# A change to a kernel

A Trainium2 kernel in raw Bass. Each change is traced through the code before it is run; then its result is given, and at the end why.

## The inputs

From the reference program:

~~~python
D_MODEL = 1024
BATCH = 1
SEQ = 512
DEPTH = 2
DEC_BATCH = 8
DEC_SEQ = 1
PAST_LEN = 2048
PAGE_SIZE = 128
N_HEADS = 8
N_KV_HEADS = 2
KV_GROUP = N_HEADS // N_KV_HEADS
ATTN_WIDTH = D_MODEL // 2
HEAD_DIM = ATTN_WIDTH // N_HEADS
ROPE_THETA = 500000.0
N_IDX_HEADS = 8
IDX_DIM = 64
TOPK_MAX = 256
Q_BLOCK = 128
POOL_WINDOWS = (2, 4, 8, 16)
N_POOL_GROUPS = len(POOL_WINDOWS)
POOL_WIDTH = D_MODEL - ATTN_WIDTH
POOL_GROUP_DIM = POOL_WIDTH // N_POOL_GROUPS
POOL_BUF = max(POOL_WINDOWS) - 1
D_FF = 2816
CONV_WIDTH = 3
RMS_EPS = 1e-6
SPLIT_SIZES = (ATTN_WIDTH, N_KV_HEADS * HEAD_DIM, N_KV_HEADS * HEAD_DIM,
               N_IDX_HEADS * IDX_DIM, IDX_DIM, N_IDX_HEADS, POOL_WIDTH)
IN_WIDTH = sum(SPLIT_SIZES)
kernel_name = "hymba_dsa_pool_convffn_step"
_drawn_inputs = setup_inputs
def setup_inputs(seed: int = 0) -> dict:
    key = jax.random.key(seed)
    ks = jax.random.split(key, 24)
    n_pages = PAST_LEN // PAGE_SIZE
    n_phys = (DEC_BATCH * n_pages * 5) // 4
    f32 = jnp.float32
    nrm = lambda k, shape, s=1.0: jax.random.normal(k, shape, f32) * s
    gain = lambda k: 1.0 + 0.05 * jax.random.normal(k, (DEPTH, D_MODEL), f32)
    page_table = jax.random.permutation(ks[7], n_phys)[:DEC_BATCH * n_pages].reshape(DEC_BATCH, n_pages).astype(jnp.int32)
    return {
        'x_prompt': nrm(ks[0], (BATCH, SEQ, D_MODEL)),
        'x_sample': nrm(ks[1], (DEC_BATCH, DEC_SEQ, D_MODEL)),
        'cache_k': nrm(ks[2], (DEPTH, n_phys, PAGE_SIZE, N_KV_HEADS, HEAD_DIM)),
        'cache_v': nrm(ks[3], (DEPTH, n_phys, PAGE_SIZE, N_KV_HEADS, HEAD_DIM)),
        'cache_idx_k': nrm(ks[4], (DEPTH, n_phys, PAGE_SIZE, IDX_DIM)),
        'state_pool': nrm(ks[5], (DEPTH, DEC_BATCH, POOL_BUF, POOL_WIDTH)),
        'state_conv': nrm(ks[6], (DEPTH, DEC_BATCH, CONV_WIDTH - 1, D_FF)),
        'page_table': page_table,
        'g_pre_mix': gain(ks[8]),
        'w_in': nrm(ks[9], (DEPTH, D_MODEL, IN_WIDTH), D_MODEL ** -0.5),
        'w_pool': nrm(ks[10], (DEPTH, N_POOL_GROUPS, POOL_GROUP_DIM, POOL_GROUP_DIM), POOL_GROUP_DIM ** -0.5),
        'pool_scale': 1.0 + 0.1 * nrm(ks[11], (DEPTH, POOL_WIDTH)),
        'w_out': nrm(ks[12], (DEPTH, D_MODEL, D_MODEL), D_MODEL ** -0.5),
        'g_post_mix': gain(ks[13]),
        'g_pre_ffn': gain(ks[14]),
        'w_gate': nrm(ks[15], (DEPTH, D_MODEL, D_FF), D_MODEL ** -0.5),
        'w_val': nrm(ks[16], (DEPTH, D_MODEL, D_FF), D_MODEL ** -0.5),
        'conv_w': nrm(ks[17], (DEPTH, CONV_WIDTH, D_FF), 0.5),
        'conv_b': nrm(ks[18], (DEPTH, D_FF), 0.02),
        'w_down': nrm(ks[19], (DEPTH, D_FF, D_MODEL), D_FF ** -0.5),
        'g_post_ffn': gain(ks[20]),
    }
def setup_inputs(seed=0):
    import zlib
    import numpy as np
    out = dict(_drawn_inputs(seed))
    spreads = {}
    factors = {'conv_b': 2.801}
    for name, (base, spread) in spreads.items():
        noise = np.random.default_rng([zlib.crc32(name.encode()), seed]).standard_normal(out[name].shape)
        drawn = base * np.exp(spread * noise) if base else spread * noise
        out[name] = __import__('jax').numpy.asarray(drawn.astype(out[name].dtype))
    for name, factor in factors.items():
        out[name] = (out[name] * factor).astype(out[name].dtype)
    return out
~~~

## The kernel

This version passes the check below. Parts that the changes do not touch are left out, as marked.

~~~python
from contextlib import ExitStack
import numpy as np
import concourse.bass as bass
# ... lines 4 to 9 stand in the diff
AX = mybir.AxisListType
P = 128
D_MODEL, SEQ, DEPTH, NB = 1024, 512, 2, 8
PAST, PAGE = 2048, 128
N_PHYS = 160
N_HEADS, HD = 8, 64
TOPK_P, TOPK_S = 128, 256
WINDOWS = (2, 4, 8, 16)
POOL_BUF = 15
D_FF = 2816
# ... lines 20 to 22 left out
KD = D_MODEL // P
NF = D_FF // P
TOK = SEQ + NB
HT = TOK // 2
NT = SEQ // P
NPG = PAST // PAGE
NPP = NPG // 2
KVW = 328
NEG = -3.0e38
TAKEN = -3.3e38
KEYS_BEFORE = {1: 0, 2: 256, 3: 640}
KEYS_ALL = 1152
# ... lines 35 to 43 left out
def constants():
    c = np.zeros((P, NCONST), np.float32)
    def put(name, a, rows=P):
        lo, hi = CO[name]
# ... lines 48 to 91 left out
    lo, hi = CO["bits"]
# ... lines 93 to 96 left out
QI_T, XP_T, Q_T, PM_T, WO_T, GV_T = 0, 4, 8, 12, 16, 24
DN_T = GV_T + 2 * NF
TILES = DN_T + KD
EVAC_DN = GV_T
EVACS = EVAC_DN + KD
C_WO, C_GV = 8, 12
C_DN = C_GV + NF
# ... lines 104 to 113 stand in the diff
        def __init__(self, name, per):
            self.sem, self.per = ctx.enter_context(nc.semaphore(name)), per
        def __call__(self, rnd, n):
            return self.sem, rnd * self.per + n
    class Steps(Signal):
# ... lines 119 to 123 left out
        def last(self):
            return self(self.rnd, self.n)
# ... lines 126 to 133 stand in the diff
            return C[0:rows, lo:hi]
        ident, ones = const("ident"), const("ones")
        xT = sb("xT", [P, KD, TOK])
        hT = sb("hT", [P, KD, TOK])
        moR = sb("moR", [P, KD * TOK])
        mo = moR[:, :].rearrange("p (k t) -> p k t", k=KD)
        yR = sb("yR", [P, NF * TOK])
        yT = yR[:, :].rearrange("p (k t) -> p k t", k=NF)
        W = sb("W", [P, 2, NF * P])
# ... lines 143 to 147 left out
        NAT = sb("NAT", [P, 5, KVW])
        kid = sb("kid", [P, 5, 2, HD])
        kT = sb("kT", [P, TOK])
        kiT = sb("kiT", [P, TOK])
        WI = sb("WI", [P, 5, 8])
        QQ = sb("QQ", [P, 8 * TOK])
# ... lines 154 to 160 stand in the diff
        ix = SQ0[0:16, 0:256].rearrange("p (w b i) -> p w b i", w=2, b=NB)
        ixf = SQ0[0:16, 256:384].rearrange("p (b i) -> p b i", b=NB)
# ... lines 163 to 169 stand in the diff
        gpm = sb("gpm", [P, KD])
        SUM = TS
        SEL = sb("SEL", [P, 3 * KEYS_ALL])
        SCT, WK, NOT = (SEL[:, i * KEYS_ALL:(i + 1) * KEYS_ALL] for i in range(3))
        M8 = sb("M8", [P, 2, 8])
        XPb = sb("XPb", [P, 4, POOL_BUF + SEQ])
        XS = sb("XS", [P, 4, NB])
        G = SEL[:, 0:2 * 522].rearrange("p (a t) -> p a t", a=2)
# ... lines 178 to 183 stand in the diff
        IK = yR[:, 0:64 * P].rearrange("p (j d) -> p j d", j=64)
        KG = yR[:, 0:16 * P].rearrange("p (j d) -> p j d", j=16)
        VG = yR[:, 2048:4096].rearrange("p (j d) -> p j d", j=16)
        KTS = yR[:, 4096:6144].rearrange("p (j d) -> p j d", j=16)
# ... lines 188 to 218 left out
        ps = ctx.enter_context(nc.psum_tensor("ps", [P, 8, 512], F32))
        def main(g):
            return ps[:, 2 * (g % 2):2 * (g % 2) + 2, 0:HT]
        def halves(ap):
            return ap.rearrange("p (f t) -> p f t", f=2)
        const_in = Signal("const_in", 0)
# ... lines 225 to 230 stand in the diff
        prep_ev = Signal("prep_ev", 4)
        x_ready = Signal("x_ready", 16)
        sq_ready = Signal("sq_ready", 16)
        sq_used = Signal("sq_used", 4 * (KD - 1))
        col_mm = Signal("col_mm", 4)
        col_var = Signal("col_var", 8)
        col_root = Signal("col_root", 4)
# ... lines 238 to 244 stand in the diff
        kid_ready = Signal("kid_ready", 1)
        kt_mm = Signal("kt_mm", 3)
        kt_ev = Signal("kt_ev", 4)
        tile_done = Signal("tile_done", TILES)
        evac = Signal("evac", EVACS)
        val_used = Signal("val_used", NF)
# ... lines 251 to 307 left out
        gate_ev = Signal("gate_ev", NF)
        conv_done = Signal("conv_done", NF)
        gelu_done = Signal("gelu_done", NF)
# ... lines 311 to 317 stand in the diff
        dve_step = Steps("dve_step", 231)
        passed = {e.engine: Signal(f"passed{i}", 0) for i, e in
                  enumerate((nc.sync, nc.gpsimd, nc.tensor, nc.scalar, nc.vector))}
        ffn_step = Steps("ffn_step", 5)
        pool_step = Signal("pool_step", 1)
        def gain(a, k):
            return V[:, 8 * a + k:8 * a + k + 1]
        G_PRE_MIX, G_POST_MIX, G_PRE_FFN, G_POST_FFN = range(4)
        def wslot(c):
            return W[:, c % 2, :]
# ... lines 328 to 331 left out
        def wait_alone(eng, sem, value):
            eng.wait_ge(sem, value)
            eng.sem_inc(passed[eng.engine].sem, 1)
# ... lines 335 to 337 left out
        def _(sp):
            sp.dma_start(C[:, :], A["consts"]).then_inc(const_in.sem, 16)
            sp.dma_start(PT[:, :, :].rearrange("p b j -> p (b j)"),
                         A["page_table"].rearrange("b j -> (b j)").partition_broadcast(P)).then_inc(const_in.sem, 16)
            sp.dma_start(x_rows, A["x_prompt"][0].rearrange("(t p) d -> p t d", p=P)).then_inc(x_in.sem, 16)
            sp.dma_start(xs_rows, A["x_sample"][:, 0, :]).then_inc(x_in.sem, 16)
            def layer(l):
                w_in = A["w_in"][l].rearrange("(k p) n -> p k n", p=P)
                def load(c):
                    s = w_in_slot[c % 2].sem
# ... lines 348 to 355 left out
                    elif c < 7:
                        for u in range(2):
                            for n in range(2):
                                c0 = Q0 + 256 * n + HD * (2 * (c - 5) + u)
                                d = P * u + HD * n
                                sp.dma_start(pair_w(c)[:, :, d:d + HD], w_in[:, :, c0:c0 + HD]).then_inc(s, 16)
# ... lines 362 to 383 left out
                sp.dma_start(v[102:124, :], A["conv_b"][l].rearrange("(k p) -> k p", p=P)).then_inc(vec_in.sem, 16)
                sp.dma_start(state_rows[0:NB * POOL_BUF, :], A["state_pool"][l].rearrange("b r c -> (b r) c")
                             ).then_inc(vec_in.sem, 16)
                sp.dma_start(conv_rows, A["state_conv"][l].rearrange("b j f -> (b j) f")).then_inc(vec_in.sem, 16)
                wait_alone(sp, *tile_done(l, 0))
# ... lines 389 to 392 left out
                for c in (3, 4):
                    wait_alone(sp, *tile_done(l, 2 * (c - 2)))
                    load(c)
                wait_alone(sp, *nat_ready(l, 1))
                for t, name in ((0, "prompt"), (4, "sample")):
# ... lines 398 to 405 left out
                    at = (lambda a, b: src[:, :, a:b]) if t == 0 else (lambda a, b: src[:, a:b])
                    sp.dma_start(kvd[0], at(0, 128)).then_inc(out_sync.sem, 16)
                    sp.dma_start(kvd[1], at(200, 328)).then_inc(out_sync.sem, 16)
                    sp.dma_start(kid_d, at(128, 192)).then_inc(out_sync.sem, 16)
                for c in (5, 6, 7):
                    wait_alone(sp, *tile_done(l, 2 * (c - 2)))
                    load(c)
                wait_alone(sp, *tile_done(l, PM_T))
                load(8)
                sp.dma_start(O["new_pool_sample"][l, :, 0:14, :], A["state_pool"][l, :, 1:15, :]
                             ).then_inc(out_sync.sem, 16)
                sp.dma_start(O["new_conv_sample"][l, :, 0, :], A["state_conv"][l, :, 1, :]
                             ).then_inc(out_sync.sem, 16)
                wait_alone(sp, *pout_ev(l, 1))
                sp.dma_start(O["new_pool_prompt"][l, 0], POUT[0:15, :]).then_inc(out_sync.sem, 16)
                sp.dma_start(O["new_pool_sample"][l, :, 14, :], POUT2[:, :]).then_inc(out_sync.sem, 16)
                wait_alone(sp, *tile_done(l, WO_T))
                load(9)
# ... lines 424 to 451 stand in the diff
                wait_alone(sp, *y_ev(0, 2 * t + 2))
                sp.dma_start(O["y_prompt"][0, t * P:(t + 1) * P, :], x_rows[:, t, :]).then_inc(y_out.sem, 16)
# ... lines 454 to 460 stand in the diff
            k_rows = A["cache_k"].rearrange("l n r h d -> (l n r) (h d)")
            v_rows = A["cache_v"].rearrange("l n r h d -> (l n r) (h d)")
            gp.wait_ge(tables.sem, 3)
            gp.wait_ge(x_turned.sem, KD)
            def cos_part(l, j):
                wait_alone(gp, *evac(l, Q_T - 4 + j + 1))
# ... lines 467 to 469 left out
            def add_updates(l, at):
                for k in range(KD):
                    wait_alone(gp, *upd(l, at + k + 1))
                    nc.gpsimd.tensor_tensor(xT[:, k, :], xT[:, k, :], mo[:, k, :], ALU.add
                                            ).then_inc(x_ready.sem, 1)
            def layer(l):
                wait_alone(gp, *tile_done(l, 0))
# ... lines 477 to 484 left out
                for j in range(4):
                    wait_alone(gp, *evac(l, XP_T + j + 1))
# ... lines 487 to 527 left out
        def _(pe):
            mm, turn = nc.tensor.matmul, nc.tensor.transpose
# ... lines 530 to 539 left out
            def token_sums(l, n):
                pe.wait_ge(*sq_used(l, (KD - 1) * (n + 1)))
# ... lines 542 to 545 left out
            def along_tokens(l, n):
                pe.wait_ge(*col_ready(l, n + 1))
                for t in range(5):
                    a, b = t * P, min(t * P + P, TOK)
                    for f in range(2):
                        lo, hi = max(a, f * HT), min(b, (f + 1) * HT)
                        if lo < hi:
                            last = mm(ps[:, 4 + f, lo - f * HT:hi - f * HT], rcol[0:b - a, t:t + 1].broadcast_to([b - a, P]),
                                      ident[0:b - a, lo - a:hi - a], start=True, stop=True)
                last.then_inc(row_mm.sem, 1)
            def arrived(l, c):
                pe.wait_ge(*w_in_slot[c % 2](l, 16 * dmas_before(c)))
            def product(g, lhsT, rhs, nk, extras=None, before=None):
                for k in range(nk):
                    if before:
                        before(k)
                    for f in range(2):
                        last = mm(ps[:, 2 * (g % 2) + f, 0:HT], lhsT(k), rhs[:, k, f * HT:(f + 1) * HT],
                                  start=(k == 0), stop=(k == nk - 1))
                    if extras and k % 2 == 1 and k < nk - 1:
                        extras.pop(0)()
# ... lines 567 to 572 stand in the diff
                turn(ps[:, 7, 0:124], vec_rows[0:124, :], ident[0:124, 0:124])
                rows = NB * POOL_BUF
# ... lines 575 to 582 left out
                for t in range(5):
                    m, bank = (P, t) if t < NT else (NB, 6)
                    pe.wait_ge(*(evac(l, 0) if t < NT else prep_ev(l, 4)))
                    for k in range(KD):
                        if t == 0:
                            pe.wait_ge(*h_ready(l, k + 1))
# ... lines 589 to 597 left out
                def partner(j):
                    pe.wait_ge(*evac(l, (QI_T if j < 4 else Q_T - 4) + j + 1))
# ... lines 600 to 610 left out
                for j in range(4):
                    if j % 2 == 0:
                        arrived(l, 1 + j // 2)
                    pe.wait_ge(*(kv_ev(l, 2 + 2 * j) if j < 2 else evac(l, j - 1)))
# ... lines 615 to 811 left out
                pe.wait_ge(*o_ev(l, NT))
                pe.wait_ge(*so_ev(l, 2))
                pe.wait_ge(*qk_used(l, UNITS))
                for m in range(KD):
                    if m % 2 == 0:
                        arrived(l, C_WO + m // 2)
                    if m >= 2:
                        pe.wait_ge(*evac(l, WO_T + m - 1))
# ... lines 820 to 860 stand in the diff
                layer(l)
            for n in range(10):
                t, half = divmod(n, 2)
                m = P if t < NT else NB
                if n == 0:
                    pe.wait_ge(*x_ready(DEPTH, KD))
# ... lines 867 to 872 left out
        def _(act):
            def copy(out, in_):
                return nc.scalar.activation(out, in_, ACT.Copy)
            for k in range(KD):
# ... lines 877 to 879 left out
                copy(xT[:, k, SEQ:TOK], ps[:, b + 1, 0:NB]).then_inc(x_ready.sem, 1)
            def roots(l, n):
                act.wait_ge(*col_var(l, 2 * n + 2))
                nc.scalar.activation(rcol[:, :], rcol[:, :], ACT.Sqrt).then_inc(col_root.sem, 1)
# ... lines 884 to 908 stand in the diff
                roots(l, 0)
                act.wait_ge(*col_ready(l, 1))
                act.wait_ge(*out_sync(l, 0))
# ... lines 912 to 918 left out
                def q_copy(j, g):
                    act.wait_ge(*tile_done(l, g + 1))
# ... lines 921 to 923 left out
                    copy(halves(QZ[:, j % 2, :]), main(g)).then_inc(evac.sem, 1)
# ... lines 925 to 931 left out
                copy(kiT[:, 0:SEQ], ps[:, 4, :]).then_inc(kt_ev.sem, 1)
                act.wait_ge(*kt_mm(l, 2))
                copy(kT[:, 0:SEQ], ps[:, 5, :]).then_inc(kt_ev.sem, 1)
                act.wait_ge(*kt_mm(l, 3))
                copy(kiT[:, SEQ:TOK], ps[:, 7, 0:NB]).then_inc(kt_ev.sem, 1)
                copy(kT[:, SEQ:TOK], ps[:, 7, 8:8 + NB]).then_inc(kt_ev.sem, 1)
# ... lines 938 to 948 left out
                lo, hi = slice(0, 64), slice(64, 128)
# ... lines 950 to 952 left out
                copy(low[:, 0], qiT[lo, :, SEQ:TOK]).then_inc(qib_ev.sem, 1)
# ... lines 954 to 983 left out
                copy(qb[lo, :, 0:4].rearrange("p b j -> p j b"), qT[lo, :, SEQ:TOK]).then_inc(qib_ev.sem, 1)
                copy(qb[hi, :, 4:8].rearrange("p b j -> p j b"), qT[hi, :, SEQ:TOK]).then_inc(qib_ev.sem, 1)
# ... lines 986 to 993 left out
                def probs_copied(i):
# ... lines 995 to 998 left out
                    copy(ART[:, i % 2, 0:n], ps[:, 4 + i % 2, 0:n]).then_inc(pt_ev.sem, 1)
# ... lines 1000 to 1013 left out
                for q in range(4):
                    act.wait_ge(*ks_mm(l, q + 1))
                    copy(KTS[:, 4 * q:4 * q + 4, :].rearrange("p j d -> p (j d)"), ps[:, 3, :]).then_inc(ks_ev.sem, 1)
                act.wait_ge(*qs_mm(l, 1))
                copy(sc2[:, :], ps[:, 3, 0:P]).then_inc(qs_ev.sem, 1)
                act.wait_ge(*qs_mm(l, 3))
                copy(SA[:, 0:256], ps[0:64, 3, P:3 * P]).then_inc(qs_ev.sem, 1)
# ... lines 1021 to 1024 left out
                copy(pT2[:, :, :].rearrange("p t c -> p (t c)"), ps[:, 3, 0:P]).then_inc(sp_ev.sem, 1)
                copy(pn[:, :], ps[0:8, 3, P:P + 64]).then_inc(sp_ev.sem, 1)
                act.wait_ge(*so_mm(l, 1))
                for n in range(2):
# ... lines 1029 to 1038 stand in the diff
                    act.wait_ge(*conv_done(l, i + 1))
                    if not first:
                        act.wait_ge(*val_used(l, i - 1))
                    nc.scalar.activation(GE[:, u, :], CV[:, u, :], ACT.Gelu_apprx_tanh).then_inc(gelu_done.sem, 1)
                    act.wait_ge(*co_mm(l, i + 1))
# ... lines 1044 to 1056 stand in the diff
            for n in range(10):
                t, half = divmod(n, 2)
                act.wait_ge(y_mm.sem, n + 1)
                dst = x_rows[:, t, :] if t < NT else xs_rows
                m = P if t < NT else NB
                copy(dst[0:m, 512 * half:512 * half + 512], ps[0:m, n % 4, :]).then_inc(y_ev.sem, 1)
# ... lines 1063 to 1070 stand in the diff
            nc.vector.memset(rcol[:, :], 1.0)
            dve.wait_ge(const_in.sem, 32)
            for g in range(2):
                r = slice(64 * g, 64 * g + 64)
                ts(idxI[r, :, :], PT[r, :, g:NPG:2], 64.0, const("row64")[r], ALU.mult, ALU.add
# ... lines 1076 to 1087 stand in the diff
                    ts(rcol[0:r, c], ps[0:r, 4, 300:305][:, c], 1.0 / D_MODEL, EPS, ALU.mult, ALU.add
# ... lines 1089 to 1096 stand in the diff
                    stt(halves(mo[:, k, :]), halves(mo[:, k, :]), gain(a, k), ps[:, 4:6, 0:HT], ALU.mult, ALU.mult
                        ).then_inc(upd.sem, 1)
            def layer(l):
                st = dve_step
                st.begin(l)
# ... lines 1102 to 1107 stand in the diff
                st.add(tt(cosR, const("cosT"), rstd[:, :], ALU.mult))
                st.add(tt(sinR, const("sinT"), rstd[:, :], ALU.mult))
# ... lines 1110 to 1118 left out
                then_wait(tt(r4[3], x1, s, ALU.mult))
                tt(x1, r4[0], r4[1], ALU.subtract)
                tt(x2, r4[2], r4[3], ALU.add).then_inc(nat_ready.sem, 1)
                ts(WI[:, :, :], NAT[:, :, 192:200], 8 ** -0.5, None, ALU.mult).then_inc(nat_ready.sem, 1)
# ... lines 1123 to 1125 left out
                def rope(j):
# ... lines 1127 to 1129 left out
                    if j < 4:
                        dve.wait_ge(*evac(l, QI_T + j + 1))
                        tt(QC[:, j % 2, :], QZ[:, j % 2, :], cosR, ALU.mult).then_inc(qc_ready.sem, 1)
                    dve.wait_ge(*rot_mm(l, j + 1))
                    tt(halves(TS[:, :]), ps[:, 6:8, 0:HT], halves(sinR), ALU.mult).then_inc(rot_used.sem, 1)
                    dve.wait_ge(*rot_used(l, j + 1))
                    dve.wait_ge(*qc_ready(l, j + 1))
                    tt(dst, TS[:, :], QC[:, j % 2, :], ALU.add).then_inc(rope_done.sem, 1)
# ... lines 1138 to 1150 left out
                def best(t, r):
                    lo, n = KEYS_BEFORE[t], P * (t + 1)
# ... lines 1153 to 1155 left out
                def taken(t, r):
                    lo, n = KEYS_BEFORE[t], P * (t + 1)
# ... lines 1158 to 1160 left out
                def chosen(t):
                    lo, n = KEYS_BEFORE[t], P * (t + 1)
# ... lines 1163 to 1286 left out
                def pick_e():
                    dve.wait_ge(*list_ev(l, 1))
                    then_wait(stt(ixf[:, :, :], ix[:, 0], float(PAGE), ix[:, 1], ALU.mult, ALU.add))
# ... lines 1290 to 1322 left out
                then_wait(tt(tmp8[:, :], ps[0:64, 3, 400:408], const("diag", 64), ALU.mult))
# ... lines 1324 to 1326 left out
                then_wait(stt(SA[:, 255:256], snegc, NEG, SA[:, 255:256], ALU.mult, ALU.add))
                nc.vector.tensor_reduce(sm[:, 0:1], SA[:, :], AX.X, ALU.max, negate=True).then_inc(ss_ready.sem, 1)
                dve.wait_ge(*se_ready(l, 1))
                then_wait(nc.vector.reciprocal(sm[:, 2:3], sm[:, 1:2]))
                ts(PA[:, :], PA[:, :], sm[:, 2:3], None, ALU.mult).then_inc(sp_ready.sem, 1)
# ... lines 1332 to 1345 stand in the diff
                        (lambda at: V[:, bass.ds(i + at, 1)])
                    w0, w1, w2, bias = (col(a) for a in (36, 36 + NF, 36 + 2 * NF, 102))
# ... lines 1348 to 1353 stand in the diff
                    else:
                        dve.wait_ge(*conv_done(l, i - 1))
                        dve.wait_ge(*co_mm(l, i - 1))
                    tt(halves(G[:, u, 2:522]), main(0), halves(rstd[:, :]), ALU.mult).then_inc(gate_ev.sem, 1)
                    dve.wait_ge(*gate_ev(l, i + 1))
                    if not first:
                        dve.wait_ge(*gelu_done(l, i - 1))
                    fs.add(ts(cv[:, 0:SEQ], g[:, 0:SEQ], w0, bias, ALU.mult, ALU.add))
                    fs.add(ts(cv[:, SEQ:TOK], cs[:, :, 0], w0, bias, ALU.mult, ALU.add))
                    dve.wait_ge(*fs.last())
                    fs.add(stt(cv[:, 0:SEQ], g[:, 1:SEQ + 1], w1, cv[:, 0:SEQ], ALU.mult, ALU.add))
# ... lines 1365 to 1370 stand in the diff
                    fs.end()
                    dve.wait_ge(*tile_done(l, i * 2 + (GV_T + 2)))
# ... lines 1373 to 1384 stand in the diff
    "y_prompt": (1, SEQ, D_MODEL), "y_sample": (NB, 1, D_MODEL),
    "new_k_prompt": (DEPTH, 1, SEQ, 2, HD), "new_v_prompt": (DEPTH, 1, SEQ, 2, HD),
    "new_ik_prompt": (DEPTH, 1, SEQ, HD), "new_pool_prompt": (DEPTH, 1, POOL_BUF, 512),
# ... lines 1388 to 1392 left out
def kernel(**inputs):
# ... lines 1394 to 1398 left out
    A = {n[3:]: nc.dram_tensor(n, a.shape, mybir.dt.from_np(a.dtype), kind="ExternalInput").ap()
         for n, a in arrays.items()}
    O = {n: nc.dram_tensor(f"out_{n}", s, F32, kind="ExternalOutput").ap() for n, s in _SHAPES.items()}
# ... lines 1402 to 1405 left out
~~~

## The check

Each version is built for the chip and then run in the instruction-level simulator with its race detector on. The run must end, and the outputs must be finite and agree with the reference within bounds. A version can fail by a data race, a semaphore race, a deadlock, NaN or inf, wrong values, a read of memory that it has not written, or a refusal by the build. The simulator fills memory that was never written with NaN and refuses most reads of bytes that still belong to an earlier tile.

## Change 1, to the kernel above

~~~diff
--- before.py
+++ after.py
@@ -4,6 +4,7 @@
 from concourse import mybir
 F32 = mybir.dt.float32
 BF16 = mybir.dt.bfloat16
+F32R = mybir.dt.float32r
 I32 = mybir.dt.int32
 ALU = mybir.AluOpType
 ACT = mybir.ActivationFunctionType
@@ -104,10 +105,11 @@
 CHUNKS = C_DN + KD
 CHUNK_DMAS = {0: 3, 1: 1, 2: 1, 3: 1, 4: 1, 5: 4, 6: 4, 7: 1, 8: 3, 9: 3, 10: 3, 11: 3}
 def dmas_before(c):
-    return sum(CHUNK_DMAS.get(i, 2 if i < C_DN else 1) for i in range(c % 2, c + 1, 2))
+    return sum(CHUNK_DMAS.get(i, 1) for i in range(c % 2, c + 1, 2))
 SLOT_DMAS = (dmas_before(CHUNKS - 2), dmas_before(CHUNKS - 1))
 UNITS = NT * N_HEADS
 BITS = 31
+SPLITS = 2 * NF + 2 * KD
 def build(nc, A, O, scratch):
     ctx = ExitStack()
     class Signal:
@@ -126,8 +128,12 @@
         def end(self):
             assert self.n == self.per, (self.sem, self.n)
     with ctx:
+        place = {}
         def sb(name, shape, dt=F32):
+            place[name] = -(-nc.sbuf_base // 32) * 32
             return ctx.enter_context(nc.sbuf_tensor(name, shape, dt))
+        def rounded(name, shape):
+            return nc.alloc_sbuf_tensor_at(name + "_r", shape, F32R, offset=place[name])
         C = sb("C", [P, NCONST])
         def const(name, rows=P):
             lo, hi = CO[name]
@@ -154,7 +160,8 @@
         qiT = QQ[:, 0:4 * TOK].rearrange("p (k t) -> p k t", k=4)
         qT = QQ[:, 4 * TOK:].rearrange("p (k t) -> p k t", k=4)
         conv_rows = QQ[0:16, 0:D_FF]
-        QZ = sb("QZ", [P, 2, TOK])
+        QZC = sb("QZC", [P, 4 * TOK])
+        QZ, QC = (QZC[:, a:a + 2 * TOK].rearrange("p (a t) -> p a t", a=2) for a in (0, 2 * TOK))
         SQ = sb("SQ", [P, 4, TOK])
         RB = SQ[:, :, 0:SEQ]
         SQ0 = SQ[:, 0, :]
@@ -163,7 +170,6 @@
         ixi = SQ0[0:16, 384:512].bitcast(I32).rearrange("p (b i) -> p b i", b=NB)
         sc2 = SQ[:, 1, 0:P]
         pT2 = SQ[:, 1, P:2 * P].rearrange("p (t c) -> p t c", t=2)
-        QC = sb("QC", [P, 2, TOK])
         TS = sb("TS", [P, TOK])
         rstd = sb("rstd", [P, TOK])
         rcol = sb("rcol", [P, 5])
@@ -178,6 +184,20 @@
         CV = SEL[:, 1044:1044 + 2 * TOK].rearrange("p (a t) -> p a t", a=2)
         GE = SEL[:, 2084:2084 + 2 * TOK].rearrange("p (a t) -> p a t", a=2)
         CVO = QQ[32:42, 0:D_FF]
+        flat = {n: rounded(n, [P, size]) for n, size in
+                (("W", 2 * NF * P), ("hT", KD * TOK), ("moR", KD * TOK), ("yR", NF * TOK), ("QZC", 4 * TOK),
+                 ("SQ", 4 * TOK), ("XPb", 4 * (POOL_BUF + SEQ)), ("QQ", 8 * TOK), ("SEL", 3 * KEYS_ALL),
+                 ("NAT", 5 * KVW), ("kid", 10 * HD), ("kT", TOK), ("kiT", TOK))}
+        def tile_of(name, a):
+            return flat[name][:, a * TOK:(a + 1) * TOK]
+        def lower_w(slot, a, b):
+            return flat["W"][:, slot * NF * P + a:slot * NF * P + b]
+        WH = [flat["QZC"], flat["SQ"]]
+        DH = [[[(0, flat["QZC"][:, 0:16 * P], 16)], [(16, flat["QQ"][:, D_FF:D_FF + 6 * P], 6)]],
+              [[(0, flat["XPb"][:, 0:16 * P], 16)],
+               [(16, flat["QQ"][:, D_FF + 6 * P:D_FF + 10 * P], 4), (20, flat["SEL"][:, 6 * TOK:6 * TOK + 2 * P], 2)]]]
+        YH = [tile_of(n, a) for n, tiles in (("NAT", range(3)), ("kid", range(1)), ("kT", range(1)), ("kiT", range(1)),
+                                             ("SEL", range(6)), ("hT", range(8)), ("SQ", range(2, 4))) for a in tiles]
         POUT, POUT2 = QZ[0:15, 0, 0:512], QZ[0:NB, 1, 0:512]
         S, S2, J, J2, SA, PA = (yR[0:64, 6144 + 257 * i:6401 + 257 * i] for i in range(6))
         posI = yR[:, 7686:8070].bitcast(I32).rearrange("p (a c) -> p a c", a=3)
@@ -225,6 +245,7 @@
         x_in = Signal("x_in", 0)
         x_turned = Signal("x_turned", 0)
         w_in_slot = [Signal("w_in_slot0", 16 * SLOT_DMAS[0]), Signal("w_in_slot1", 16 * SLOT_DMAS[1])]
+        w_val_slot = [Signal(f"w_val_slot{u}", 16 * NF // 2) for u in range(2)]
         vec_in = Signal("vec_in", 16 * 9)
         pages_in = Signal("pages_in", 16 * 64)
         prep_mm = Signal("prep_mm", 1)
@@ -238,7 +259,13 @@
         col_ready = Signal("col_ready", 4)
         row_mm = Signal("row_mm", 4)
         rstd_ready = Signal("rstd_ready", 2)
-        h_ready = Signal("h_ready", 16)
+        h_ready = Signal("h_ready", KD)
+        hhi_ready = Signal("hhi_ready", KD)
+        hlo_ready = Signal("hlo_ready", KD)
+        whi_ready = Signal("whi_ready", SPLITS)
+        wlo_ready = Signal("wlo_ready", SPLITS)
+        yhi_ready = Signal("yhi_ready", NF)
+        ylo_ready = Signal("ylo_ready", NF)
         kv_mm = Signal("kv_mm", 5)
         kv_ev = Signal("kv_ev", 5)
         nat_ready = Signal("nat_ready", 2)
@@ -311,7 +338,8 @@
         y_ready = val_used
         co_mm = Signal("co_mm", NF)
         co_ev = Signal("co_ev", NF)
-        out_sync = Signal("out_sync", 16 * 12)
+        out_conv = Signal("out_conv", 16 * 2)
+        out_sync = Signal("out_sync", 16 * 10)
         y_mm = Signal("y_mm", 0)
         y_ev = Signal("y_ev", 0)
         y_out = Signal("y_out", 0)
@@ -424,28 +452,33 @@
                 for c in (10, 11):
                     wait_alone(sp, *tile_done(l, WO_T + 2 * (c - 9)))
                     load(c)
-                def gate_value(i, slot):
-                    d = W[:, slot, 0:2048].rearrange("p (a k n) -> p a k n", a=2, k=KD)
-                    for a, name in enumerate(("w_gate", "w_val")):
-                        sp.dma_start(d[:, a], A[name][l].rearrange("(k p) (i n) -> p k i n", p=P, n=P)[:, :, i, :]
-                                     ).then_inc(w_in_slot[slot].sem, 16)
-                wait_alone(sp, *tile_done(l, WO_T + 6))
-                gate_value(0, 0)
-                wait_alone(sp, *tile_done(l, WO_T + 8))
-                gate_value(1, 1)
-                with sp.Fori(1, NF // 2) as i:
+                def gate_or_value(i, slot, a):
+                    d = W[:, slot, 1024 * a:1024 * (a + 1)].rearrange("p (k n) -> p k n", k=KD)
+                    w = A[("w_gate", "w_val")[a]][l].rearrange("(k p) (i n) -> p k i n", p=P, n=P)
+                    sp.dma_start(d, w[:, :, i, :]).then_inc((w_in_slot, w_val_slot)[a][slot].sem, 16)
+                def down(m, slot):
+                    sp.dma_start(wslot(slot)[:, :].rearrange("p (k n) -> p k n", k=NF),
+                                 A["w_down"][l].rearrange("(k p) (m n) -> p k m n", p=P, n=P)[:, :, m, :]
+                                 ).then_inc(w_in_slot[slot].sem, 16)
+                for i in range(2):
+                    wait_alone(sp, *tile_done(l, WO_T + 6 + 2 * i))
+                    for a in range(2):
+                        gate_or_value(i, i, a)
+                with sp.Fori(1, NF // 2) as r:
                     for u in range(2):
-                        wait_alone(sp, tile_done.sem, l * TILES + i * 4 + (GV_T - 4 + 2 * u + 2))
-                        gate_value(i * 2 + u, u)
-                with sp.Fori(0, KD // 2) as m:
+                        for a in range(2):
+                            wait_alone(sp, tile_done.sem, l * TILES + r * 4 + (GV_T - 4 + 2 * u + a + 1))
+                            gate_or_value(r * 2 + u, u, a)
+                for m in range(2):
+                    wait_alone(sp, *tile_done(l, DN_T - 2 + 2 * m))
+                    down(m, m)
+                with sp.Fori(1, KD // 2) as m:
                     for u in range(2):
                         wait_alone(sp, tile_done.sem, l * TILES + m * 2 + (DN_T - 1 + u))
-                        sp.dma_start(wslot(u)[:, :].rearrange("p (k n) -> p k n", k=NF),
-                                     A["w_down"][l].rearrange("(k p) (m n) -> p k m n", p=P, n=P)[:, :, m * 2 + u, :]
-                                     ).then_inc(w_in_slot[u].sem, 16)
+                        down(m * 2 + u, u)
                 wait_alone(sp, *co_ev(l, NF))
-                sp.dma_start(O["new_conv_prompt"][l, 0], CVO[0:2, :]).then_inc(out_sync.sem, 16)
-                sp.dma_start(O["new_conv_sample"][l, :, 1, :], CVO[2:10, :]).then_inc(out_sync.sem, 16)
+                sp.dma_start(O["new_conv_prompt"][l, 0], CVO[0:2, :]).then_inc(out_conv.sem, 16)
+                sp.dma_start(O["new_conv_sample"][l, :, 1, :], CVO[2:10, :]).then_inc(out_conv.sem, 16)
             with sp.Fori(0, DEPTH) as l:
                 layer(l)
             for t in range(NT):
@@ -454,7 +487,8 @@
             wait_alone(sp, *y_ev(0, 10))
             sp.dma_start(O["y_sample"][:, 0, :], xs_rows).then_inc(y_out.sem, 16)
             sp.wait_ge(y_out.sem, 16 * 5)
-            sp.wait_ge(out_sync.sem, 16 * 12 * DEPTH)
+            sp.wait_ge(out_sync.sem, 16 * 10 * DEPTH)
+            sp.wait_ge(out_conv.sem, 16 * 2 * DEPTH)
         @block.gpsimd
         def _(gp):
             page_pairs = A["cache_idx_k"].rearrange("l n (r e) d -> (l n r) (e d)", e=2)
@@ -567,6 +601,15 @@
                 last.then_inc(tile_done.sem, 1)
                 if extras:
                     extras.pop(0)()
+            def product_in_parts(g, hi, lo, xhi, xlo, nk, before=None):
+                for k in range(nk):
+                    if before:
+                        before(k)
+                    for n, (w, x) in enumerate(((hi, xhi), (hi, xlo), (lo, xhi))):
+                        for f in range(2):
+                            last = mm(ps[:, 2 * (g % 2) + f, 0:HT], w(k), x(k)[:, f * HT:(f + 1) * HT],
+                                      start=(k == 0 and n == 0), stop=(k == nk - 1 and n == 2))
+                last.then_inc(tile_done.sem, 1)
             def layer(l):
                 pe.wait_ge(*vec_in(l, 16 * 9))
                 pe.wait_ge(*co_ev(l, 0))
@@ -820,41 +863,49 @@
                     tile8(WO_T + m, C_WO + m // 2, m % 2)
                 token_sums(l, 1)
                 along_tokens(l, 1)
-                def gate_value(i, r, u, first):
-                    slot = w_in_slot[u]
-                    pe.wait_ge(slot.sem, l * slot.per + r * 32 + 16 * (dmas_before(C_GV - 2 + u) + 2))
-                    w = W[:, u, 0:2048].rearrange("p (a k n) -> p a k n", a=2, k=KD)
-                    def h_there(k):
-                        pe.wait_ge(*h_ready(l, KD + k + 1))
-                    if first and u == 0:
+                def gate_value(i, u, first):
+                    def parts(g, before=None):
+                        pe.wait_ge(*wlo_ready(l, i * 2 + (g + 1)))
+                        product_in_parts(g, lambda k: WH[u][:, 1024 * g + P * k:1024 * g + P * (k + 1)],
+                                         lambda k: lower_w(u, 1024 * g + P * k, 1024 * g + P * (k + 1)),
+                                         lambda k: tile_of("moR", k), lambda k: tile_of("hT", k), KD, before)
+                    at_start = first and u == 0
+                    if at_start:
                         pe.wait_ge(*evac(l, GV_T))
                     else:
                         pe.wait_ge(*gate_ev(l, i))
-                    product(0, lambda k: w[:, 0, k, :], hT, KD, before=h_there if first and u == 0 else None)
-                    if first and u == 0:
+                    parts(0, (lambda k: pe.wait_ge(*hlo_ready(l, k + 1))) if at_start else None)
+                    if at_start:
                         token_sums(l, 2)
                     else:
                         pe.wait_ge(*val_used(l, i))
-                    product(1, lambda k: w[:, 1, k, :], hT, KD,
-                            before=(lambda k: along_tokens(l, 2) if k == 3 else None) if first and u == 0 else None)
+                    parts(1, (lambda k: along_tokens(l, 2) if k == 3 else None) if at_start else None)
                     pe.wait_ge(*gate_ev(l, i + 1))
                     if not first:
                         pe.wait_ge(*co_ev(l, i - 1))
                     turn(ps[0:10, 6 + u, 0:P], G[:, u, 512:522], ident).then_inc(co_mm.sem, 1)
                 for u in range(2):
-                    gate_value(u, 0, u, True)
+                    gate_value(u, u, True)
                 with pe.Fori(1, NF // 2) as r:
                     for u in range(2):
-                        gate_value(r * 2 + u, r, u, False)
+                        gate_value(r * 2 + u, u, False)
                 for m in range(KD):
-                    arrived(l, C_DN + m)
                     if m < 2:
                         pe.wait_ge(*val_used(l, NF))
                         pe.wait_ge(*gate_ev(l, NF))
                     else:
                         pe.wait_ge(*evac(l, EVAC_DN + m - 1))
-                    c = C_DN + m
-                    product(DN_T + m, lambda k: wslot(c)[:, k * P:(k + 1) * P], yT, NF)
+                    def there(k):
+                        if k in (0, 16):
+                            pe.wait_ge(*wlo_ready(l, 2 * NF + 2 * m + (2 if k else 1)))
+                        if m == 0:
+                            pe.wait_ge(*ylo_ready(l, k + 1))
+                    def upper(k):
+                        for k0, at, n in DH[m % 2][0] + DH[m % 2][1]:
+                            if k0 <= k < k0 + n:
+                                return at[:, P * (k - k0):P * (k - k0 + 1)]
+                    product_in_parts(DN_T + m, upper, lambda k: lower_w(m % 2, k * P, (k + 1) * P),
+                                     lambda k: YH[k], lambda k: tile_of("yR", k), NF, there)
                 token_sums(l, 3)
                 along_tokens(l, 3)
             with pe.Fori(0, DEPTH) as l:
@@ -884,25 +935,30 @@
             def rstd_copied(l, n):
                 act.wait_ge(*row_mm(l, n + 1))
                 copy(halves(rstd[:, :]), ps[:, 4:6, 0:HT]).then_inc(rstd_ready.sem, 1)
+            def squares_at(n, k):
+                return SQ[:, k % (2 if n == 3 else 4), :]
             def square_free(l, n, k):
-                if k >= 4:
-                    act.wait_ge(*sq_used(l, (KD - 1) * n + max(k - 4, 1)))
-            def h_and_squares(l, n, gain_of):
+                room = 2 if n == 3 else 4
+                if k >= room:
+                    act.wait_ge(*sq_used(l, (KD - 1) * n + max(k - room, 1)))
+            def h_and_squares(l, n, gain_of, h, signal):
                 for k in range(KD):
                     act.wait_ge(*x_ready(l, 4 * n + k + 1))
-                    nc.scalar.activation(hT[:, k, :], xT[:, k, :], ACT.Copy, scale=gain_of(k)).then_inc(h_ready.sem, 1)
+                    nc.scalar.activation(h(k), xT[:, k, :], ACT.Copy, scale=gain_of(k)).then_inc(signal.sem, 1)
                     square_free(l, n, k)
-                    nc.scalar.activation(SQ[:, k % 4, :], xT[:, k, :], ACT.Square).then_inc(sq_ready.sem, 1)
+                    nc.scalar.activation(squares_at(n, k), xT[:, k, :], ACT.Square).then_inc(sq_ready.sem, 1)
+            def upper(out, in_, signal):
+                copy(out, in_).then_inc(signal.sem, 1)
             def output_tile(l, n, g, k):
                 act.wait_ge(*tile_done(l, g + 1))
                 square_free(l, n, k)
                 copy(halves(mo[:, k, :]), main(g))
-                nc.scalar.activation(halves(SQ[:, k % 4, :]), main(g), ACT.Square).then_inc(evac.sem, 1)
+                nc.scalar.activation(halves(squares_at(n, k)), main(g), ACT.Square).then_inc(evac.sem, 1)
             def layer(l):
                 act.wait_ge(*prep_mm(l, 1))
                 copy(gpm[:, :], ps[:, 7, KD * G_PRE_MIX:KD * (G_PRE_MIX + 1)]).then_inc(prep_ev.sem, 1)
                 act.wait_ge(*prep_ev(l, 1))
-                h_and_squares(l, 0, lambda k: gpm[:, k:k + 1])
+                h_and_squares(l, 0, lambda k: gpm[:, k:k + 1], lambda k: hT[:, k, :], h_ready)
                 copy(V[:, 0:124], ps[:, 7, 0:124]).then_inc(prep_ev.sem, 1)
                 copy(prevs[:, :], ps[:, 7, P:P + 32]).then_inc(prep_ev.sem, 1)
                 copy(conv_T[:, :, :].rearrange("p i c -> p (i c)"), ps[:, 6, 0:16 * NF]).then_inc(prep_ev.sem, 1)
@@ -1029,10 +1085,37 @@
                     r = slice(64 * n, 64 * n + 64)
                     o = ps[r, 3, 256:320].rearrange("p (b h) -> p h b", b=NB)
                     copy(hT[r, 0:4, SEQ:TOK], o[:, 4 * n:4 * n + 4, :]).then_inc(so_ev.sem, 1)
+                def upper_weights(i, r, u, a, first=False):
+                    if a:
+                        act.wait_ge(w_val_slot[u].sem, l * w_val_slot[u].per + r * 16 + 16)
+                    else:
+                        act.wait_ge(w_in_slot[u].sem, l * w_in_slot[u].per + r * 16 + 16 * (dmas_before(C_GV - 2 + u) + 1))
+                    if not first:
+                        act.wait_ge(*tile_done(l, i * 2 + (GV_T - 4 + a + 1)))
+                    upper(WH[u][:, 1024 * a:1024 * (a + 1)], W[:, u, 1024 * a:1024 * (a + 1)], whi_ready)
+                def upper_down(m):
+                    act.wait_ge(*w_in_slot[m % 2](l, 16 * dmas_before(C_DN + m)))
+                    if m < 2:
+                        act.wait_ge(*tile_done(l, DN_T - 2 + 2 * m))
+                    for part in DH[m % 2]:
+                        for k0, at, n in part:
+                            last = copy(at, wslot(m)[:, P * k0:P * (k0 + n)])
+                        last.then_inc(whi_ready.sem, 1)
+                def upper_y(tiles):
+                    for k in tiles:
+                        act.wait_ge(*val_used(l, k + 1))
+                        upper(YH[k], yT[:, k, :], yhi_ready)
                 for m in range(KD):
+                    if m == KD - 1:
+                        act.wait_ge(*out_sync(l, 16 * 10))
+                        for a in range(2):
+                            upper_weights(0, 0, 0, a, True)
                     output_tile(l, 1, WO_T + m, m)
                 roots(l, 1)
-                h_and_squares(l, 2, lambda k: gain(G_PRE_FFN, k))
+                h_and_squares(l, 2, lambda k: gain(G_PRE_FFN, k), lambda k: tile_of("moR", k), hhi_ready)
+                act.wait_ge(*sq_used(l, (KD - 1) * 3))
+                for a in range(2):
+                    upper_weights(1, 0, 1, a, True)
                 roots(l, 2)
                 rstd_copied(l, 2)
                 def gate_tile(i, u, first):
@@ -1044,13 +1127,30 @@
                     out = CVO[:, :].rearrange("p (i n) -> p i n", n=P)
                     copy(out[:, i:i + 1, :] if isinstance(i, int) else out[:, bass.ds(i, 1), :],
                          ps[0:10, 6 + u, 0:P].rearrange("p (a n) -> p a n", a=1)).then_inc(co_ev.sem, 1)
-                for u in range(2):
-                    gate_tile(u, u, True)
-                with act.Fori(1, NF // 2) as r:
+                gate_tile(0, 0, True)
+                for a in range(2):
+                    upper_weights(2, 1, 0, a)
+                gate_tile(1, 1, True)
+                with act.Fori(1, NF // 2 - 1) as r:
                     for u in range(2):
+                        for a in range(2):
+                            upper_weights(r * 2 + (u + 1), r + u, 1 - u, a)
                         gate_tile(r * 2 + u, u, False)
+                upper_weights(NF - 1, NF // 2 - 1, 1, 0)
+                upper_y(range(0, 3))
+                upper_weights(NF - 1, NF // 2 - 1, 1, 1)
+                gate_tile(NF - 2, 0, False)
+                upper_y(range(3, 6))
+                gate_tile(NF - 1, 1, False)
+                upper_down(0)
+                act.wait_ge(*val_used(l, NF))
+                act.wait_ge(*tile_done(l, DN_T))
+                upper_y(range(6, NF))
+                upper_down(1)
                 for m in range(KD):
                     output_tile(l, 3, DN_T + m, m)
+                    if m + 2 < KD:
+                        upper_down(m + 2)
                 roots(l, 3)
             with act.Fori(0, DEPTH) as l:
                 layer(l)
@@ -1063,8 +1163,6 @@
         @block.vector
         def _(dve):
             tt, ts, stt = nc.vector.tensor_tensor, nc.vector.tensor_scalar, nc.vector.scalar_tensor_tensor
-            nc.vector.memset(NAT[:, :, :], 0.0)
-            nc.vector.memset(XPb[:, :, 0:POOL_BUF], 0.0)
             nc.vector.memset(qib[:, :, :], 0.0)
             nc.vector.memset(qb[:, :, :], 0.0)
             nc.vector.memset(base[:, :], 0.0)
@@ -1076,12 +1174,15 @@
                    ).then_inc(tables.sem, 1)
             nc.vector.tensor_copy(phys[:, :, :, :], PT[:, :, :].rearrange("p b (j two) -> p two b j", two=2)
                                   ).then_inc(tables.sem, 1)
-            def sum_squares(l, n, ready):
+            def sum_squares(l, n, ready, before=None):
                 for k in range(1, KD):
+                    if before:
+                        before(k)
                     dve.wait_ge(*ready(k))
                     if k >= 2:
                         dve.wait_ge(*sq_used(l, (KD - 1) * n + k - 1))
-                    tt(SUM[:, :], (SUM if k >= 2 else SQ[:, 0])[:, :], SQ[:, k % 4, :], ALU.add).then_inc(sq_used.sem, 1)
+                    tt(SUM[:, :], (SUM if k >= 2 else SQ[:, 0])[:, :], SQ[:, k % (2 if n == 3 else 4), :], ALU.add
+                       ).then_inc(sq_used.sem, 1)
             def inverse_root(l, n):
                 dve.wait_ge(*col_mm(l, n + 1))
                 for r, c in ((P, slice(0, NT)), (NB, slice(NT, NT + 1))):
@@ -1089,8 +1190,8 @@
                        ).then_inc(col_var.sem, 1)
                 dve.wait_ge(*col_root(l, n + 1))
                 nc.vector.reciprocal(rcol[:, :], rcol[:, :]).then_inc(col_ready.sem, 1)
-            def update(l, n, a, ready):
-                sum_squares(l, n, ready)
+            def update(l, n, a, ready, before=None):
+                sum_squares(l, n, ready, before)
                 inverse_root(l, n)
                 dve.wait_ge(*row_mm(l, n + 1))
                 for k in range(KD):
@@ -1102,6 +1203,8 @@
                 def then_wait(ins):
                     st.add(ins)
                     wait_alone(dve, *st.last())
+                nc.vector.memset(XPb[:, :, 0:POOL_BUF], 0.0)
+                nc.vector.memset(NAT[:, NT, :], 0.0)
                 sum_squares(l, 0, lambda k: sq_ready(l, k + 1))
                 inverse_root(l, 0)
                 dve.wait_ge(*rstd_ready(l, 1))
@@ -1332,14 +1435,41 @@
                 dve.wait_ge(*sp_ready(l, 1))
                 ts(pnd[:, :], const("diag", 64), PA[:, 256:257], None, ALU.mult).then_inc(sp_ready.sem, 1)
                 st.add(ts(base[:, :], base[:, :], float(N_PHYS * PAGE), None, ALU.add))
-                update(l, 1, G_POST_MIX, lambda k: evac(l, WO_T + k + 1))
-                sum_squares(l, 2, lambda k: sq_ready(l, KD + k + 1))
+                def lower_weights(i, u, a):
+                    dve.wait_ge(*whi_ready(l, i * 2 + (a + 1)))
+                    at = slice(1024 * a, 1024 * (a + 1))
+                    tt(lower_w(u, at.start, at.stop), W[:, u, at], WH[u][:, at], ALU.subtract
+                       ).then_inc(wlo_ready.sem, 1)
+                def lower_down(m):
+                    for p, part in enumerate(DH[m % 2]):
+                        dve.wait_ge(*whi_ready(l, 2 * NF + 2 * m + p + 1))
+                        for k0, at, n in part:
+                            last = tt(lower_w(m % 2, P * k0, P * (k0 + n)), wslot(m)[:, P * k0:P * (k0 + n)], at,
+                                      ALU.subtract)
+                        last.then_inc(wlo_ready.sem, 1)
+                def lower_y(tiles):
+                    for k in tiles:
+                        dve.wait_ge(*yhi_ready(l, k + 1))
+                        tt(tile_of("yR", k), yT[:, k, :], YH[k], ALU.subtract).then_inc(ylo_ready.sem, 1)
+                def lower_h(k):
+                    dve.wait_ge(*hhi_ready(l, k + 1))
+                    stt(tile_of("hT", k), xT[:, k, :], gain(G_PRE_FFN, k), tile_of("moR", k), ALU.mult,
+                        ALU.subtract).then_inc(hlo_ready.sem, 1)
+                def before_add(k):
+                    if k == KD - 1:
+                        for a in range(2):
+                            lower_weights(0, 0, a)
+                update(l, 1, G_POST_MIX, lambda k: evac(l, WO_T + k + 1), before_add)
+                lower_h(0)
+                sum_squares(l, 2, lambda k: sq_ready(l, KD + k + 1), lower_h)
+                for a in range(2):
+                    lower_weights(1, 1, a)
                 inverse_root(l, 2)
                 for u in range(2):
                     ms = nc.vector.memset(G[:, u, 0:2], 0.0)
                 then_wait(ms)
                 st.end()
-                def conv_tile(i, u, rnd, first):
+                def conv_tile(i, u, rnd, first, split_next=True):
                     fs = ffn_step
                     fs.begin(rnd * 2 + u)
                     col = (lambda at: V[:, at + i:at + i + 1]) if isinstance(i, int) else \
@@ -1348,6 +1478,8 @@
                     cs = conv_T[:, i:i + 1, :] if isinstance(i, int) else conv_T[:, bass.ds(i, 1), :]
                     cs = cs.rearrange("p a (b j) -> p (a b) j", j=2)
                     g, cv = G[:, u, :], CV[:, u, :]
+                    if split_next:
+                        lower_weights(i + 1, 1 - u, 0)
                     dve.wait_ge(*tile_done(l, i * 2 + (GV_T + 1)))
                     if first:
                         dve.wait_ge(*rstd_ready(l, 2))
@@ -1365,6 +1497,8 @@
                     fs.add(stt(cv[:, SEQ:TOK], cs[:, :, 1], w1, cv[:, SEQ:TOK], ALU.mult, ALU.add))
                     dve.wait_ge(*fs.last())
                     stt(cv[:, :], g[:, 2:TOK + 2], w2, cv[:, :], ALU.mult, ALU.add).then_inc(conv_done.sem, 1)
+                    if split_next:
+                        lower_weights(i + 1, 1 - u, 1)
                     dve.wait_ge(*gelu_done(l, i + 1))
                     fs.add(tt(GE[:, u, :], GE[:, u, :], rstd[:, :], ALU.mult))
                     dve.wait_ge(*fs.last())
@@ -1373,12 +1507,20 @@
                     y = yT[:, i:i + 1, :] if isinstance(i, int) else yT[:, bass.ds(i, 1), :]
                     tt(y.rearrange("p a (f t) -> p (a f) t", f=2), halves(GE[:, u, :]), main(1), ALU.mult
                        ).then_inc(val_used.sem, 1)
-                for u in range(2):
-                    conv_tile(u, u, l * (NF // 2), True)
-                with dve.Fori(1, NF // 2) as r:
+                conv_tile(0, 0, l * (NF // 2), True, False)
+                conv_tile(1, 1, l * (NF // 2), True)
+                with dve.Fori(1, NF // 2 - 1) as r:
                     for u in range(2):
                         conv_tile(r * 2 + u, u, l * (NF // 2) + r, False)
-                update(l, 3, G_POST_FFN, lambda k: evac(l, EVAC_DN + k + 1))
+                last = l * (NF // 2) + (NF // 2 - 1)
+                conv_tile(NF - 2, 0, last, False)
+                lower_y(range(6))
+                conv_tile(NF - 1, 1, last, False, False)
+                lower_down(0)
+                lower_y(range(6, NF))
+                lower_down(1)
+                update(l, 3, G_POST_FFN, lambda k: evac(l, EVAC_DN + k + 1),
+                       lambda k: lower_down(k + 1) if k + 1 < KD else None)
             with dve.Fori(0, DEPTH) as l:
                 layer(l)
 _SHAPES = {
~~~

### Trace

1. The hunks in order.
 - `F32R` is added. `dmas_before` counts one DMA per gate chunk. `SPLITS = 2*22 + 2*8 = 60`.
 - `place` and `rounded` give float32r views at existing addresses. `QZ` and `QC` merge into `QZC`, and `flat`, `WH`, `DH`, `YH` are carved from existing buffers.
 - Semaphores: `w_val_slot`, `hhi/hlo`, `whi/wlo`, `yhi/ylo` are new. `out_sync` shrinks from 12 to 10 DMAs per layer, and `out_conv` takes the other 2.
 - SP: gate and value loads are split, `down` is split, and the two CVO stores signal `out_conv`, which is waited for at the end.
 - PE: `product_in_parts`, with three products per k, in banks 0 to 3.
 - ACT: upper parts, and two SQ slots for n == 3. DVE: lower parts, with the NAT and XPb memsets moved into the layer.

2. View sizes. `QZC`, `SQ`: 2080 elements against 2048 used by `WH`. `XPb`: 4*527 = 2108 against 2048. `NAT`: 1640 against 3*520 = 1560. `kid`: 640 against 520. `SEL`: 3456 against 3120 + 256 = 3376. `QQ`: 4160 against 2816 + 1280 = 4096. `YH` has 3+1+1+1+6+8+2 = 22 tiles, equal to NF. No byte total grows.

3. Is every float32r operand written under that view before PE reads it? `upper` and `copy(at, ...)` write WH, DH and YH on ACT; DVE writes `lower_w`, the `yR` and `hT` tiles. ACT writes moR through `tile_of("moR", k)`. All are SBUF, both engines may write it, and the matmuls stream 260 columns into one bank. `start` is on the first of the three products at k = 0 only and `stop` on the last, so the accumulation group in each bank is single.

4. Slot counts. `dmas_before(10)` = 3+1+1+4+3+3 = 15. Gate 0 waits for 16*(15+1); r = 1 for 16*17. Eleven gates and four down loads give 30, which equals `SLOT_DMAS[0]`. `w_val_slot` has 11 loads per layer and per 16*11. `whi`: 44 gate and value halves plus 16 down parts = 60. `out_sync`: six key/value stores, two DRAM copies and two POUT stores = 10. All agree.

5. Start of the FFN: can ACT stall at m = 7? `upper_weights(0, 0, 0, a, True)` needs the load issued after `tile_done(l, WO_T + 6)`. PE reaches tiles WO_T+6 and +7 on evacs up to WO_T+6, which ACT produced at m ≤ 5. The `out_sync(l, 160)` stores are issued before `load(9)`. WH[0] overwrites POUT only after this wait. WH[1] overwrites SQ after `sq_used(l, 21)`. It closes.

6. DVE at n = 2: `lower_h(k)` waits for `hhi_ready` k+1, which ACT raises before `square_free`. At k = 4 ACT wants `sq_used` 15, given by DVE's k = 1. No cycle. moR tile k is rewritten after `x_ready` 8+k+1, that is, after GpSimd's add has read it.

7. Gate loop. First: `conv_tile(1, ...)` waits for `whi_ready` 5, raised after `gate_tile(0, 0, True)`, which needs only conv tile 0 and `co_mm` 1. Middle, r = 5, u = 0: ACT prepares i = 11 into slot 1 after `tile_done` GV_T+18+a+1, which is tile i = 9 of the same slot. Its value product needs `val_used` 9, already given. Last, r = 9, u = 1: i = 20, round 10; i = 21 follows after the loop. SP reloads half a of a slot only after the product that read that half. It closes.

8. Tail. `lower_y(range(6))` waits for `yhi_ready` 6, raised after `gate_tile(NF - 2, 0, False)`, which depends on no conv tile after 20. YH tiles 6 to 21 overwrite SEL, hT and SQ after `val_used(l, NF)` and `tile_done(l, DN_T)`. GE slot 1 ends at 3124 while DH[1] begins at 3120: a four-column overlap, but `upper_down(1)` comes after `val_used(l, NF)`, the last GE read. It closes.

9. Down loop. m = 2: `upper_down(2)` follows `output_tile` 0, so DH[0] is free. DVE's `lower_down(2)` comes before the sum at k = 1, whose `sq_used` 22 lets ACT do k = 2. k = 4 wants 23, given at k = 2. m = 7: `upper_down(7)` follows tile 5. SQ slots 0 and 1 do not meet YH tiles 20 and 21 in slots 2 and 3. No cycle.

10. Moved memsets. `XPb[:, :, 0:POOL_BUF]` and `NAT[:, NT, :]` are cleared after `update(l, 3, ...)`, whose evacs follow every tile_done of the layer, so PE is done with DH[1] and YH. NAT's output stores finished before ACT's `out_sync(l, 16 * 10)`. The lines that write NAT tiles 0 to 3 are left out.

11. What did the removed share of `out_sync` protect? Before, ACT's `act.wait_ge(*out_sync(l, 0))` at layer 1 meant 192: all twelve stores of layer 0, including those from `CVO[0:2, :]` and `CVO[2:10, :]`. Now the same line means 160, which the ten other stores alone meet. CVO is `QQ[32:42, 0:D_FF]`.

12. Who overwrites CVO in layer 1? `qiT = QQ[:, 0:4 * TOK]` is columns 0 to 2079 on all partitions, so 32 to 41 too. `rope(j)` ends in `tt(dst, TS[:, :], QC[:, j % 2, :], ALU.add)`; the definition of `dst` is left out, but for j < 4 it serves `QI_T`, and `copy(low[:, 0], qiT[lo, :, SEQ:TOK])` reads qiT. `qT` starts at 2080 and also overlaps CVO. ACT itself writes CVO again through `co_ev` in layer 1.

13. Does anything else await those stores? `out_conv` is a new name, so no unchanged line can wait for it; its only wait is `sp.wait_ge(out_conv.sem, 16 * 2 * DEPTH)` after the loop. SP waits for `co_ev(l, NF)` before issuing, which orders the writes of CVO before the reads, not the reads before later writes. Layer 1's weight loads follow on the same SP queue, and rope depends on them. Does their arrival imply the stores have read CVO? The Trainium skill's DMA page says completion is not FIFO per issuing engine: a later DMA's semaphore says nothing about other engines of an earlier one. CVO's short-row stores and the 128-partition loads may use different engines. The chain does not close.

14. Weighing. Counts, slots, views and the wait graph close. The one open access is layer 1's overwrite of `QQ[32:42, 0:2816]` while layer 0's two `out_conv` stores may still read it. In time the stores probably end long before rope, so values would likely stay right, but nothing orders the accesses, and the detector should report it. The doubt is whether it counts DMAs of one queue as ordered. The forecast is a data race.

Verdict before the run: it fails with a data race (chance of passing: 35 in 100).

### Result

The version passed the check.

## Why change 1 passed

A near version read memory that it had not written, or went out of bounds:

~~~text
RuntimeError: Attempt to read data for sbuf tensor NAT (id: 17) accessed memory that's potentially conflicting with
  - NAT_r_58 (line 136, 
~~~

From that version to this one:

~~~diff
--- before.py
+++ after.py
@@ -1164,5 +1164,4 @@
         def _(dve):
             tt, ts, stt = nc.vector.tensor_tensor, nc.vector.tensor_scalar, nc.vector.scalar_tensor_tensor
-            nc.vector.memset(NAT[:, :, :], 0.0)
             nc.vector.memset(qib[:, :, :], 0.0)
             nc.vector.memset(qb[:, :, :], 0.0)
@@ -1206,4 +1205,5 @@
                     wait_alone(dve, *st.last())
                 nc.vector.memset(XPb[:, :, 0:POOL_BUF], 0.0)
+                nc.vector.memset(NAT[:, NT, :], 0.0)
                 sum_squares(l, 0, lambda k: sq_ready(l, k + 1))
                 inverse_root(l, 0)
~~~

The easiest place to break is the sample tile of `NAT`. `YH` takes three tiles of 520 columns from its float32r view, columns 0 to 1559. Tile `NT` of `NAT` starts at 4*328 = 1312, so `upper(YH[k], yT[:, k, :], yhi_ready)` overwrites part of it in every layer. The next layer's product refills only 8 rows there (`m, bank = (P, t) if t < NT else (NB, 6)`), yet `ts(WI[:, :, :], NAT[:, :, 192:200], ...)` reads 128 partitions, including columns 1504 to 1511 of the buffer. On partitions 8 to 127 those bytes would still belong to `NAT_r`.

`nc.vector.memset(NAT[:, NT, :], 0.0)` inside `layer(l)` gives them back to `NAT` before each layer's reads. Tiles 0 to 3 have full-height products.

The near version cleared `NAT` once, before the layer loop. Its message, a read of `NAT` conflicting with `NAT_r`, fits a read in the second layer; the message names no instruction. The rule, that most reads of bytes written under another tensor's name are refused, comes from the check and the message.

On a chip. No chip run of this version is shown, and a pass in the simulator leaves that open.

The trace in hindsight. Step 13 failed. It quoted that completion is not FIFO per issuing engine, and then supposed that the stores and the loads may use different engines. The same page says that within one queue of one SDMA engine, a completed later descriptor means earlier ones have finished reading. The `CVO` stores have 2 and 8 rows, so by the page's rule they use the lowest 2 and 8 engines. A later 128-partition load on SP uses all 16, and its full count therefore covers those reads. The shape of the load for the first rope chunks is left out, so this closure is likely; how the detector ordered the pair is not shown. Steps 11 and 12 are true as they stand: the wait no longer covers the two stores, and layer 1 does overwrite `CVO`. Step 14's forecast rested on the gap in step 13.

Step 10 asked only whether the moved memset came after earlier uses. It did not ask why `NAT[:, NT, :]` needs clearing in each layer, though the 8-row product, the 128-partition `WI` read and the `YH` columns are all printed.

To carry over. When a persistent buffer is reused under a second view inside a loop, find reads wider than that iteration's writes and check that a clear kept from before the loop is repeated. For an earlier DMA that only reads, compare the engine sets on the same queue before calling its source bytes unprotected.
